# A change to a kernel

A Trainium2 kernel in raw Bass. Each change is traced through the code before it is run; then its result is given, and at the end why.

## The inputs

From the reference program:

~~~python
D_MODEL = 1024
BATCH = 1
SEQ = 256
DEPTH = 2
N_MIXERS = 4
EPS = 1e-6
Q_BLOCK = 128
CHUNK = 128
MLA_HEADS = 8
MLA_NOPE = 128
MLA_ROPE = 64
MLA_V = 128
MLA_Q_LORA = 384
MLA_KV_LORA = 256
ROPE_THETA = 10000.0
DIFF_HEADS = 8
DIFF_HD = D_MODEL // (2 * DIFF_HEADS)
MLSTM_HEADS = 8
MLSTM_QK = D_MODEL // 2 // MLSTM_HEADS
MLSTM_V = D_MODEL // MLSTM_HEADS
RET_HEADS = D_MODEL // 256
RET_QK = 256
RET_V = 2 * D_MODEL // RET_HEADS
FFN_HIDDEN = 2816
CONV_W = 3
DEPTH_2 = 1
HEAD_DIM = 64
MOBA_HEADS = 8
MOBA_BLOCK = 256
MOBA_TOPK = 3
DSA_HEADS = 8
DSA_MAX_TOPK = 256
IDX_HEADS = 8
IDX_DIM = 64
N_GROUPS = 4
EXPERTS_PER_GROUP = 8
N_EXPERTS = N_GROUPS * EXPERTS_PER_GROUP
EXPERT_TOPK = 2
EXPERT_FF = 512
DISPATCH_BLOCK = 256
Q_CHUNK = 128
RMS_EPS = 1e-6
NEG = -1e30
MOBA_WIDTH = MOBA_HEADS * HEAD_DIM
DSA_WIDTH = DSA_HEADS * HEAD_DIM
IDX_SCALE = (IDX_HEADS * IDX_DIM) ** -0.5
IN_COLS = sum(IN_SIZES)
SPLIT_POINTS = tuple(int(v) for v in np.cumsum(IN_SIZES)[:-1])
def setup_inputs(seed=0):
    out = dict(first_inputs(seed))
    for name, value in second_inputs(seed + 1).items():
        if name != "x":
            out[name + "_2"] = value
    return out
def setup_inputs(seed=0):
    import zlib
    import numpy as np
    out = dict(_drawn_inputs(seed))
    spreads = {}
    factors = {'ffn_conv_b': 3.262,
     'diff_subln_g': 3.859,
     'g_mix_2': 4.96,
     'g_ffn_2': 4.033,
     'b_group_2': 8.0,
     'b_expert_2': 8.0,
     'g_final_2': 2.836}
    for name, (base, spread) in spreads.items():
        noise = np.random.default_rng([zlib.crc32(name.encode()), seed]).standard_normal(out[name].shape)
        drawn = base * np.exp(spread * noise) if base else spread * noise
        out[name] = __import__('jax').numpy.asarray(drawn.astype(out[name].dtype))
    for name, factor in factors.items():
        out[name] = (out[name] * factor).astype(out[name].dtype)
    return out
~~~

## The kernel

This version passes the check below. Parts that the changes do not touch are left out, as marked.

~~~python
from contextlib import ExitStack
import numpy as np
import concourse.bass as bass
from concourse import mybir
F32 = mybir.dt.float32
F32R = mybir.dt.float32r
I32 = mybir.dt.int32
ALU = mybir.AluOpType
ACT = mybir.ActivationFunctionType
AX = mybir.AxisListType.X
P = 128
S = 256
NT = S // P
D = 1024
KT = D // P
# ... lines 16 to 21 left out
HD = 64
HD_SCALE = float(HD) ** -0.5
# ... lines 24 to 29 left out
NE, EF = 32, 512
NG, EPG = 4, 8
CAP = 64
ROUNDS = S // CAP
NP = NE // 2
PIECE = 2048
RING = 4
# ... lines 37 to 40 left out
TURN_PAIRS = 4
C_ID, C_TRI, C_ONE, C_IOTA = 0, 128, 256, 384
C_DIST = 448
C_CAUS = C_DIST + NT * S
C_COS = C_CAUS + NT * S
C_SIN = C_COS + NT * HD
C_END = C_SIN + NT * HD
# ... lines 48 to 68 left out
def plan():
# ... lines 70 to 141 left out
    for name, n in [("x3", 4), ("x4", 4), ("qi", 4), ("row", 1), ("qa", 2), ("qi_t", 2),
# ... lines 143 to 159 left out
    for name, n in [
# ... lines 161 to 163 left out
        ("gates", 8), ("pa", 2), ("pb", 2), ("wout", 4), ("end", 0),
# ... lines 165 to 168 left out
def build(nc, A, cst, out):
    G, A_, BANK, TURNS, W = plan()
    ctx = ExitStack()
    with ctx:
        def sb(name, shape, dt=F32):
            return ctx.enter_context(nc.sbuf_tensor(name, shape, dt))
        def sem(name):
            return ctx.enter_context(nc.semaphore(name))
        bank = [ctx.enter_context(nc.psum_tensor(f"bank{b}", [P, 512], F32)) for b in range(8)]
        with nc.sbuf_tensor("raw", [P, RING, PIECE], F32) as raw, \
# ... lines 179 to 193 stand in the diff
        xspare = sb("xspare", [P, 2 * HALF])
        hh, hl = sb("hh", [P, 4, S], F32R), sb("hl", [P, 4, S], F32R)
# ... lines 196 to 201 stand in the diff
        def r3(ap, **k):
            return ap.rearrange("p (a b) -> p a b", **k)
        qT, kT = r3(view(0, 2048), b=S), r3(view(2048, 2048), b=S)
        vtok = r3(view(4096, 2048), b=D)
        otok = r3(view(6144, 2048), b=D)
        sc_sb = view(8192, 2048).rearrange("p (c j t k) -> p c j t k", c=2, j=2, t=NT)
        rt = r3(view(8192, 1024), b=512)
        qrT = r3(view(9216, 1024), b=S)
        rr = r3(view(10240, 1024), b=512)
        pT = view(10240, 1024).rearrange("p (c k q) -> p c k q", c=2, k=NT)
        krT = view(11264, 256)
        mla_rr = r3(view(6144, 1024), b=512)
        scratch = view(11520, 128)
        pr_sb = xn[:, :, :].rearrange("p a (b c) -> p (a b) c", c=NT * S)
        def prob(hd, j, maps, t, k0=0, n=S):
            return pr_sb[:, (maps * hd + j) % 4, t * S + k0:t * S + k0 + n]
        def duo(x, j, t, k0=0, n=S):
            i = (2 * x + j) % 6
            at = S * t + k0
            return pr_sb[:, i, at:at + n] if i < 4 else gpost[:, 512 * (i - 4) + at:512 * (i - 4) + at + n]
        cqn, ckvn = r3(view(0, 2 * QL), b=QL), r3(view(2048, NT * KVL), b=KVL)
        krr = r3(view(4096, NT * P), b=P)
        cq, ckv = (xh[:, 0:3], xl[:, 0:3]), (xh[:, 3:5], xl[:, 3:5])
        qaT, kaT = r3(view(0, 1024), b=S), r3(view(1024, 1024), b=S)
# ... lines 226 to 231 stand in the diff
        tanh_of = [view(4096, 2048), view(0, 2048)]
        diag = r3(view(7168, NT * P), b=P)
# ... lines 234 to 244 stand in the diff
        lg = r3(view(10432, NT * 36), b=36)
        rb = view(10504, 512)
        gpair = r3(view(11016, NT * 2), b=2)
        gslot = view(11020, 1)
        xT = r3(view(4096, 2048), b=S)
        flag = sb("flag", [P, 1], I32)
        wi, top8 = sb("wi", [P, NT, 8]), sb("top8", [P, NT, 8])
        ss_o, rs_o = sb("ss_o", [P, 16]), sb("rs_o", [P, 16])
        w4, g_top, g_first = rb[:, 0:4], rb[:, 4:6], rb[:, 6:8]
        r_minus, r_sums, r_scale = rb[:, 8:12], rb[:, 12:16], rb[:, 16:18]
        top_of, two_of = r3(rb[:, 32:48], b=8), r3(rb[:, 48:64], b=8)
        g_hot, g_not, g_exp = (r3(rb[:, 64 + 8 * n:72 + 8 * n], b=NG) for n in range(3))
        e_of, e_left, e_exp = (r3(rb[:, 128 + 64 * n:192 + 64 * n], b=NE) for n in range(3))
        bank_full = [sem(f"bank_full{b}") for b in range(8)]
        bank_moved = [sem(f"bank_moved{b}") for b in range(8)]
        arrived, second_half = [sem(f"arrived{c}") for c in range(SLOTS)], sem("second_half")
        slots_used = sem("slots_used")
        piece_here = [sem(f"piece_here{b}") for b in range(RING)]
        high_ready, low_ready, pieces_used = sem("high_ready"), sem("low_ready"), sem("pieces_used")
        x_high = sem("x_high")
        gpre_here, gpost_here = sem("gpre_here"), sem("gpost_here")
        s_const, s_tables, s_rows, s_x, s_gains, s_mla = (
            sem(n) for n in ("s_const", "s_tables", "s_rows", "s_x", "s_gains", "s_mla"))
        vec = sem("vec")
        h_ready, h_squares = sem("h_ready"), sem("h_squares")
        eps_set, sums_ready, guessed = sem("eps_set"), sem("sums_ready"), sem("guessed")
        xn_ready, scales_ready = sem("xn_ready"), sem("scales_ready")
        down_squares = sem("down_squares")
        post_squares = sem("post_squares")
        neg_max, exped, probs = sem("neg_max"), sem("exped"), sem("probs")
        pair_squares, logged = sem("pair_squares"), sem("logged")
        o_ready, scored, diag_ready = sem("o_ready"), sem("scored"), sem("diag_ready")
        rectified, gate_scaled = sem("rectified"), sem("gate_scaled")
        lam_dots, lam_exps = sem("lam_dots"), sem("lam_exps")
        up_full, centre, conv_done = sem("up_full"), sem("centre"), sem("conv_done")
# ... lines 280 to 289 stand in the diff
        last_added, last_squares, last_sums, gained = (
            sem(n) for n in ("last_added", "last_squares", "last_sums", "gained"))
        out_ready, stored = [sem(f"out_ready{t}") for t in range(NT)], sem("stored")
        def full(eng, g):
            eng.wait_ge(bank_full[BANK[g]], TURNS[g] + 1)
        def moved(eng, g):
            eng.wait_ge(bank_moved[BANK[g]], TURNS[g] + 1)
        tail = [(W["end"] - RING + x) % RING for x in range(RING)]
        pairs_of = [ring[:, 2 * x:2 * x + 2, :].rearrange("p a n -> p (a n)") for x in range(RING // 2 + PARTS)]
# ... lines 299 to 308 left out
        def have(eng, j, x, four):
            for e in range(2):
                c, turn = slot_of(j, x, e)
                eng.wait_ge(arrived[c], 48 * four + (16 * turn + 16))
        ident = cs[:, C_ID:C_ID + P]
        caus = r3(cs[:, C_CAUS:C_CAUS + NT * S], b=S)
        dist = r3(cs[:, C_DIST:C_DIST + NT * S], b=S)
        cos = r3(cs[:, C_COS:C_COS + NT * HD], b=HD)
        sin = r3(cs[:, C_SIN:C_SIN + NT * HD], b=HD)
# ... lines 318 to 326 left out
        def _(sp):
# ... lines 328 to 342 left out
            def pre_gains(n, src):
                if n:
                    sp.wait_ge(xn_ready, 4 * n)
                sp.dma_start(gpre[:, :], src.partition_broadcast(P)).then_inc(gpre_here, 16)
            def post_gains(n, src):
# ... lines 348 to 351 left out
                sp.dma_start(gpost[:, :], src.partition_broadcast(P)).then_inc(gpost_here, 16)
            for t in range(NT):
                sp.dma_start(h[:, t, :], A["x"][0, t * P:t * P + P, :]).then_inc(s_x, 16)
            sp.dma_start(cs[:, C_ID:C_ID + P], cst[:, C_ID:C_ID + P]).then_inc(s_const, 16)
# ... lines 356 to 359 left out
            sp.dma_start(cs[:, P:], cst[:, P:]).then_inc(s_tables, 16)
            sp.dma_start(gpost[:, 0:QL], A["mla_q_norm_g"][0].partition_broadcast(P)).then_inc(s_mla, 16)
            sp.dma_start(gpost[:, QL:QL + KVL], A["mla_kv_norm_g"][0].partition_broadcast(P)).then_inc(s_mla, 16)
# ... lines 363 to 443 left out
            def four_pairs(i, four, begins=False, ends=False):
                for j in range(TURN_PAIRS):
                    for x, name in enumerate(["w1_2", "w3_2", "w2_2"]):
                        w = A[name][0].rearrange("e (p k) n -> p e (k n)", p=P)
                        for e in range(2):
# ... lines 449 to 451 left out
                            elif e == 0:
                                sp.wait_ge(slots_used, 12 * four + (3 * j + x - SLOTS // 2 + 1))
                            if ends and j == TURN_PAIRS - 1 and x == 2:
                                continue
                            sp.dma_start(slots[c].unsqueeze(1), w[:, bass.ds(8 * i + (2 * j + e), 1), :]).then_inc(arrived[c], 16)
                if ends:
                    for a, done in enumerate((arrived, [second_half] * SLOTS)):
                        for e in range(2):
                            c = slot_of(j, 2, e)[0]
                            sp.dma_start(slots[c][:, a * HALF:a * HALF + HALF].unsqueeze(1),
                                         w[:, bass.ds(8 * i + (2 * j + e), 1), a * HALF:a * HALF + HALF]).then_inc(done[c], 16)
# ... lines 463 to 466 left out
            sp.wait_ge(flag_ready, 1)
# ... lines 468 to 472 left out
            for n in range(2):
                for t in range(NT):
                    sp.wait_ge(out_ready[t], n + 1)
                    sp.dma_start(out[0, t * P:t * P + P, 512 * n:512 * n + 512],
                                 xn[:, t, 512 * n:512 * n + 512]).then_inc(stored, 16)
            sp.wait_ge(stored, 32 * NT)
        @block.gpsimd
        def _(pool):
            def lows(p, n=PIECE, turn=0):
                pool.wait_ge(high_ready, p + 1 + TURN * turn)
                pool.tensor_tensor(low[:, p % PARTS, 0:n], raw[:, p % RING, 0:n], high[:, p % PARTS, 0:n],
                                   ALU.subtract).then_inc(low_ready, 1)
# ... lines 485 to 497 left out
        def _(pe):
# ... lines 499 to 509 left out
            def product(out_, a, b, start, stop):
                first = pe.matmul(out_, a[0], b[0], start=start, stop=False)
                pe.matmul(out_, a[0], b[1], start=False, stop=False)
                return first, pe.matmul(out_, a[1], b[0], start=False, stop=stop)
            def transposes(g, blocks):
                b = begin(g)
                at = 0
# ... lines 517 to 540 left out
            def by_token(g0, p0, x, k_counts, widths, order=None, k_from=0, k_all=None, x_from=0):
# ... lines 542 to 545 left out
                for n, ks in enumerate(k_counts):
# ... lines 547 to 549 left out
                    for ct in sorted(cols, key=lambda ct: group[ct]):
                        c, t = ct
                        at = sum(widths[:c])
                        if k0 == 0:
                            begin(group[ct])
                        for k in range(ks):
                            k_tile(k0 + k)
                            first, ins = product(bank[BANK[group[ct]]][:, 0:widths[c]],
# ... lines 558 to 565 left out
            def by_feature(g, ws, x, kt):
                b = begin(g)
                for n, w in enumerate(ws):
                    for k in range(kt):
                        k_tile(k)
                        first, ins = product(b[:, n * S:n * S + S], [y[:, k] for y in w], [y[:, k, :] for y in x],
# ... lines 572 to 574 left out
            def square_out(name, p0, x, first=0, n=None):
                blocks = x[0].shape[1]
                by_token(G[name], p0 + first, x, [2] * (n or blocks // 2), [512, 512], lambda c, t: 2 * t + c,
                         2 * first, blocks)
            def attention(name, q_of, k_of, values, by_tokens, ready, beside=None):
                heads, maps = STAGES[name]
                sc, tr, ou = A_[name]
                for s in range(heads + 3):
# ... lines 583 to 608 left out
                    if s >= 3:
                        hd = s - 3
                        moved(pe, tr[hd])
                        if by_tokens:
                            b = bank[BANK[ou[hd]]] if hd % 2 else begin(ou[hd])
                            for t in range(NT):
                                at = S * (hd % 2) + t * P
# ... lines 616 to 618 left out
                        else:
# ... lines 620 to 622 left out
                            at = 64 * (hd % 2) if m == 64 else 0
# ... lines 624 to 713 left out
            def ffn(l):
                b = W[f"ffn{l}"]
                n0 = l * FT
                def up(p, j, turn=0):
                    pe.wait_ge(low_ready, p + 1 + TURN * turn)
                    w = [y[:, p % PARTS, :].rearrange("p (k a n) -> p k a n", a=2, n=P) for y in (high, low)]
                    for a in range(2):
                        for k in range(KT):
                            k_tile(k)
                            first, ins = product(bank[j % 4][:, a * S:a * S + S], [y[:, k, a, :] for y in w],
# ... lines 724 to 727 left out
                def down(p, j, n, turn=0, start=False, stop=False):
                    pe.wait_ge(low_ready, p + 1 + TURN * turn)
                    w = parts(p, 2, D)
                    for x in range(2):
                        pe.wait_ge(hid_ready, n + (n0 + 1 + x))
                        for t in range(NT):
                            for hf in range(2):
                                first, ins = product(bank[4 + 2 * t + hf][:, :],
# ... lines 736 to 826 left out
            for hd in range(8):
                b = begin(G["index"] + hd)
                at = 64 * (hd % 2)
# ... lines 830 to 868 left out
            for s in range(steps + 3):
# ... lines 870 to 899 left out
                if 2 <= s < steps + 2:
                    x = s - 2
                    pe.wait_ge(probs, att_done[0] + x + 1)
                    for j in range(2):
                        b = begin(tr[x, j])
                        for k in range(NT):
                            for t in range(NT):
                                ins = pe.transpose(b[:, k * S + t * P:k * S + t * P + P],
                                                   duo(x, j, t, k * P, P), ident)
# ... lines 909 to 921 left out
            for m in range(4):
                moved(pe, G["pb"] + m)
                by_token(G["hyb_o"], W["wout"] + m, ((xh[:, 4:8], xl[:, 4:8]), (hh, hl))[m // 2], [2], [512, 512],
                         lambda c, t: 2 * t + c, 2 * m, KT, x_from=4 * (m // 2))
            pe.wait_ge(s_gains, 16 * 5)
            pe.wait_ge(s_tables, 16)
            for t in range(NT):
                for q in range(2):
                    pe.wait_ge(xn_ready, 4 * 5 + 2 * t + q + 1)
                    transposes((G["x5b"] if t else G["x5"]) + q, [xn[:, t, P * k:P * k + P] for k in range(4 * q, 4 * q + 4)])
                b = begin(G["router1"] if t else G["router"])
                for k in range(KT):
                    if k % 4 == 0:
                        moved(pe, (G["x5b"] if t else G["x5"]) + k // 4)
                    ins = pe.matmul(b[:, 0:NG + NE], xT[:, k, t * P:t * P + P], wr[:, k, :], start=k == 0, stop=k == KT - 1)
                end(ins, G["router1"] if t else G["router"])
            b = begin(G["pos"])
            keep_clock(12, b, hl)
            pe.wait_ge(mask_ready, 1)
            tri, one = cs[:, C_TRI:C_TRI + P], cs[:, C_ONE:C_ONE + P]
            pe.matmul(b[:, 0:NE], tri, mask[:, 0, :], start=True, stop=True)
            pe.matmul(b[:, NE:2 * NE], one, mask[:, 0, :], start=True, stop=False)
            pe.matmul(b[:, NE:2 * NE], tri, mask[:, 1, :], start=False, stop=True)
# ... lines 945 to 975 stand in the diff
                pe.wait_ge(y_low, 1 + hf + 2 * n)
                for t in range(NT):
                    for x, y in enumerate((yh, yl)):
                        ins = pe.matmul(bank[4 + 2 * t + hf][:, :], selT[:, odd, t, :], y[:, 512 * hf:512 * hf + 512],
# ... lines 980 to 1015 stand in the diff
                        have(pe, j, 2, four)
                    elif k == 2 and by_halves:
                        pe.wait_ge(second_half, 32)
                    for hf in range(2):
                        for e in range(2):
                            ins = pe.matmul(bank[1 + hf][CAP * e:CAP * e + CAP, :], hidT[:, k, CAP * e:CAP * e + CAP],
                                            rows_of(j, 2, e, k, D)[:, 512 * hf:512 * hf + 512],
                                            start=k == 0, stop=k == 3)
                        if k == 3:
                            ins.then_inc(y_full, 1)
                if last:
# ... lines 1027 to 1033 stand in the diff
                    for j in range(TURN_PAIRS):
                        pair(base + TURN_PAIRS * i + j, j, fours + i)
# ... lines 1036 to 1042 stand in the diff
                pe.wait_ge(flag_ready, 1)
                return pe.value_load(flag[0:1, 0:1], min_val=0, max_val=1)
            over = one_round(0, 0, first=True, behind=overflow)
            with pe.If(over):
                with pe.Fori(1, ROUNDS) as r:
                    pe.wait_ge(last_added, 4 * r)
                    one_round(r * NP, r * (NP // TURN_PAIRS))
        @block.scalar
        def _(act):
            ready = [0]
            def high_of(p, n=PIECE, turn=0):
# ... lines 1054 to 1056 left out
                act.activation(high[:, p % PARTS, 0:n], raw[:, p % RING, 0:n], ACT.Copy).then_inc(high_ready, 1)
            def split(last):
                while ready[0] <= min(last, W["end"] - 1):
                    high_of(ready[0], WIDTH[ready[0]])
                    ready[0] += 1
            def squares(dst, src, junk, done, scale=1.0):
                act.activation(junk, src, ACT.Square, scale=scale, accum_out=dst).then_inc(done, 1)
            def h_sums(site, dst=16, junk=None):
                for t in range(NT):
# ... lines 1066 to 1069 left out
                    squares(st[:, t:t + 1], h[:, t, :], xn[:, t, :] if junk is None else view(junk + D * t, D), h_squares)
                act.wait_ge(h_squares, 2 * site + 2)
                guess(st[:, dst:dst + 2], st[:, 0:2], D)
            def guess(dst, sums, width):
                act.activation(dst, sums, ACT.Abs_reciprocal_sqrt, bias=eps_t[:, 0:1],
                               scale=1.0 / width).then_inc(guessed, 1)
# ... lines 1076 to 1079 left out
            def copy(g, dst, src, func=ACT.Copy, scale=1.0):
                full(act, g)
                act.activation(dst, src, func, scale=scale).then_inc(bank_moved[BANK[g]], 1)
            def high_part(g, dst, src, scale=1.0):
                full(act, g)
                act.activation(dst, src, ACT.Copy, scale=scale).then_inc(x_high, 1)
            def high_tiles(name, order, n, first=0, scale=1.0):
                for x, (t, q) in enumerate(order):
                    g = G[name] + x
                    high_part(g, xh[:, first + n * q:first + n * q + n, t * P:t * P + P],
# ... lines 1090 to 1195 left out
            def tile(n, b, par, under_conv, under_inner):
                act.wait_ge(up_full, 1 + n)
                for a in range(2):
                    act.activation(fbuf[b][a], bank[b][:, a * S:a * S + S], ACT.Identity,
                                   bias=par(3, a), scale=par(1, a)).then_inc(centre, 1)
                under_conv()
                act.wait_ge(conv_done, 1 + n)
                act.activation(bank[b][:, 0:S], fbuf[b][0], ACT.Square, scale=0.044715 ** 0.5).then_inc(g_squared, 1)
                under_inner()
                act.wait_ge(g_inner, 1 + n)
                act.activation(bank[b][:, S:2 * S], fbuf[b][2], ACT.Tanh, scale=(2 / np.pi) ** 0.5).then_inc(tanhed, 1)
# ... lines 1207 to 1236 left out
            def two_heads(g, name):
                copy(g, view(512 * int(name[1]) + 2048 * (name[0] == "k"), 512), bank[BANK[g]][:, :],
                     scale=HD_SCALE if name[0] == "k" else 1.0)
# ... lines 1240 to 1255 left out
            def head_out(g, hd, b):
                if hd % 2:
                    full(act, g)
                    for x in range(4):
                        at = 2 * (hd - 1) + x
# ... lines 1261 to 1264 left out
                    act.activation(r, ss_o[:, 2 * hd - 2:2 * hd + 2], ACT.Ln, bias=eps_t[:, 0:1],
                                   scale=1.0 / P).then_inc(logged, 1)
                    act.wait_ge(logged, hd // 2 + 1)
                    act.activation(r, r, ACT.Exp, scale=-0.5).then_inc(guessed, 1)
# ... lines 1269 to 1305 left out
            for s in range(steps + 3):
                c = s % 2
                split(W["vb"] + (used[s - 1] if s else 0) + 3)
                if s < steps:
                    act.wait_ge(neg_max, heads_done[0] + s + 1)
                    for j in range(2):
                        for t in range(NT):
                            act.activation(duo(s, j, t), sc_sb[:, c, j, t, :], ACT.Exp, bias=att[:, 1, c, j, t:t + 1],
                                           scale=-1.0, accum_out=att[:, 2, c, j, t:t + 1]).then_inc(exped, 1)
# ... lines 1315 to 1317 left out
                if s == 1:
                    for t in range(NT):
                        copy(G["vb"] + t, vb[:, t, :], bank[BANK[G["vb"] + t]][:, :], scale=st[:, 28 + t:29 + t])
                for n in GATES.get(s - 1, []):
                    act.wait_ge(gate_scaled, n + 1)
                    g = G[f"g{n}"]
                    act.activation(tanh_of[n // 4][:, 512 * (n % 4):512 * (n % 4) + 512], bank[BANK[g]][:, :], ACT.Tanh,
                                   scale=0.5).then_inc(bank_moved[BANK[g]], 1)
# ... lines 1326 to 1336 left out
            for m in range(4):
                g = G["pb"] + m
                act.wait_ge(gate_scaled, 8 + m + 1)
                act.activation(mixed[0][m // 2][:, 2 * (m % 2):2 * (m % 2) + 2, :].rearrange("p a b -> p (a b)"),
                               bank[BANK[g]][:, :], ACT.Copy, scale=0.5).then_inc(x_high, 1)
            split(W["end"])
            for t in range(NT):
                act.wait_ge(h_ready, 2 * 4 + t + 1)
                squares(st[:, t:t + 1], h[:, t, :], view(2048 + D * t, D), h_squares)
                if t:
                    act.wait_ge(h_squares, 2 * 5 + 2)
                    guess(st[:, 16:18], st[:, 0:2], D)
                for q in range(2):
                    g = (G["x5b"] if t else G["x5"]) + q
# ... lines 1351 to 1357 stand in the diff
                act.activation(g_exp[:, t, :], lg[:, t, 0:NG], ACT.Exp, bias=r_minus[:, t:t + 1],
                               accum_out=r_sums[:, t:t + 1]).then_inc(logits_exp, 1)
                act.activation(e_exp[:, t, :], e_of[:, t, :], ACT.Exp,
                               bias=r_minus[:, 2 + t:3 + t]).then_inc(logits_exp, 1)
            def pair(n):
                act.wait_ge(h1_full, 1 + n)
                act.activation(silu, bank[0][:, :], ACT.Silu).then_inc(silu_ready, 1)
                act.wait_ge(hidT_full, 1 + n)
                act.activation(hidT.rearrange("p a b -> p (a b)"), bank[0][:, :], ACT.Copy).then_inc(hidT_ready, 1)
                for hf in range(2):
                    act.wait_ge(y_full, 2 * n + (1 + hf))
                    act.activation(yh[:, 512 * hf:512 * hf + 512], bank[1 + hf][:, :], ACT.Copy).then_inc(y_high, 1)
            act.wait_ge(flag_ready, 1)
            over = act.value_load(flag[0:1, 0:1], min_val=0, max_val=1)
            with act.Fori(0, NP) as i:
                pair(i)
            with act.If(over):
                with act.Fori(NP, ROUNDS * NP) as n:
                    pair(n)
# ... lines 1377 to 1383 left out
            guess(st[:, 16:18], st[:, 18:20], D)
            act.wait_ge(gained, 5)
            for hf in range(2):
                x = xn[:, 1, 512 * hf:512 * hf + 512]
                act.activation(x, x, ACT.Copy, scale=st[:, 17:18]).then_inc(out_ready[1], 1)
        @block.vector
        def _(dve):
            steps = [0]
            def link(ins):
                steps[0] += 1
                ins.then_inc(vec, 1)
                dve.wait_ge(vec, steps[0])
            def refined(dst, src, width=D, n=2):
                v2, a = ([st[:, at + x:at + x + 1] for x in range(n)] for at in (32, 48))
# ... lines 1398 to 1400 left out
                link(ins)
# ... lines 1402 to 1412 left out
            def blocks(ap, n):
                return ap[:, 0:n * P].rearrange("p (a b) -> p a b", b=P)
# ... lines 1415 to 1443 left out
            def x_gained(name, site):
                dve.wait_ge(gpre_here, 16 * (site + 1))
                for t, q in HALVES:
                    dve.wait_ge(*((h_ready, 2 * (site - 1) + t + 1) if site else (s_x, 32)))
                    x = slice(512 * q, 512 * q + 512)
                    dve.tensor_tensor(xn[:, t, x], h[:, t, x], gpre[:, x], ALU.mult).then_inc(xn_ready, 1)
# ... lines 1450 to 1477 left out
            def rope(g, t, nh, moves, off=0):
# ... lines 1479 to 1484 left out
                scale = st[:, 28 + t:29 + t]
# ... lines 1486 to 1556 left out
            for t in range(NT):
                dve.scalar_tensor_tensor(cqn[:, t, :], bank[BANK[g + t]][:, 0:QL], st[:, 20 + t:21 + t],
                                         gpost[:, 0:QL], ALU.mult, ALU.mult).then_inc(bank_moved[BANK[g + t]], 1)
# ... lines 1560 to 1607 left out
            def tile(n, b, par):
# ... lines 1609 to 1627 left out
                dve.tensor_tensor(hl[:, b, :], u[1], hh[:, b, :], ALU.subtract).then_inc(hid_ready, 1)
            def ffn(l):
                for j in range(6):
                    tile(l * FT + j, j % 4, lambda w, a: convT[:, l, w, a, j:j + 1])
                with dve.Fori(0, 2) as i:
                    dve.tensor_copy(cpar[:, :, :, :], convT[:, l, :, :, bass.ds(8 * i + 6, 8)]).then_inc(params_set, 1)
# ... lines 1634 to 1649 left out
            def outputs_scaled(m):
# ... lines 1651 to 1655 left out
                dve.tensor_tensor(otok[:, :, S * m:S * m + S].rearrange("p t (j d) -> p j t d", d=P),
                                  bank[BANK[g]][:, :].rearrange("p (j t d) -> p j t d", j=2, t=NT),
                                  spread(r3(r, b=NT), 2, NT, P), ALU.mult).then_inc(bank_moved[BANK[g]], 1)
# ... lines 1659 to 1742 left out
            for s in range(duos + 4):
                c = s % 2
                if s < duos:
# ... lines 1746 to 1748 left out
                    for j in range(2):
                        g = sc[s, j]
                        full(dve, g)
                        dve.scalar_tensor_tensor(sc_sb[:, c, j], mask_, factor, bank[BANK[g]][:, :].rearrange(
                            "p (t k) -> p t k", t=NT), ALU.mult, ALU.subtract).then_inc(bank_moved[BANK[g]], 1)
# ... lines 1754 to 1757 left out
                for n in GATES.get(s - 1, []):
# ... lines 1759 to 1761 left out
                    dve.tensor_tensor(x, x, scale_row.unsqueeze(1).to_broadcast([P, 2, S]), ALU.mult).then_inc(gate_scaled, 1)
# ... lines 1763 to 1778 left out
            for m in range(4):
# ... lines 1780 to 1784 left out
                link(dve.scalar_tensor_tensor(x, tanh_of[1][:, 512 * m:512 * m + 512], 1.0, x, ALU.add, ALU.mult))
# ... lines 1786 to 1788 left out
            for t in range(NT):
# ... lines 1790 to 1798 left out
                for q in range(2):
                    src, gain = (y.rearrange("p (d k) -> p k d", k=KT)[:, 4 * q:4 * q + 4, :] for y in (h[:, t, :], gpre[:, :]))
                    dve.tensor_tensor(blocks(xn[:, t, 512 * q:512 * q + 512], 4), src, gain, ALU.mult).then_inc(xn_ready, 1)
            dve.memset(two_of, 3e38)
            dve.tensor_scalar(w4, cs[:, C_IOTA:C_IOTA + NG], -1.0, float(NG), ALU.mult, ALU.add)
            dve.wait_ge(h_squares, 2 * 5 + 2)
            refined(st[:, 16:18], st[:, 0:2])
            dve.tensor_copy(st[:, 22:24], st[:, 16:18]).then_inc(row_scale, 1)
# ... lines 1807 to 1812 left out
            link(dve.tensor_reduce(g_top, lg[:, :, 0:NG], AX, ALU.max))
            for t in range(NT):
                ins = dve.scalar_tensor_tensor(g_hot[:, t, :], lg[:, t, 0:NG], g_top[:, t:t + 1], w4, ALU.is_equal, ALU.mult)
            link(ins)
            link(dve.tensor_reduce(g_first, g_hot, AX, ALU.max))
            link(dve.tensor_tensor(g_not, g_hot, spread(g_first, NT, NG), ALU.not_equal))
            for t in range(NT):
                ins = dve.scalar_tensor_tensor(e_of[:, t, :].rearrange("p (g e) -> p g e", g=NG),
                                               g_not[:, t, :].unsqueeze(2).to_broadcast([P, NG, EPG]), NEG,
                                               lg[:, t, NG:].rearrange("p (g e) -> p g e", g=NG), ALU.mult, ALU.add)
            link(ins)
            for t in range(NT):
                ins = dve.max(top_of[:, t, :], e_of[:, t, :])
            link(ins)
            link(dve.tensor_copy(two_of[:, :, 0:2], top_of[:, :, 0:2]))
            for t in range(NT):
                ins = dve.match_replace(e_left[:, t, :], two_of[:, t, :], e_of[:, t, :], -3e38)
            link(ins)
# ... lines 1831 to 1836 stand in the diff
            link(dve.scalar_tensor_tensor(posm, bank[BANK[g]][:, 0:2 * NE].rearrange("p (t e) -> p t e", t=NT), 1.0, mask,
                                          ALU.add, ALU.mult))
            link(dve.tensor_scalar(posm, posm, -1.0, None, ALU.add))
# ... lines 1840 to 1872 stand in the diff
                                      yh[:, 512 * hf:512 * hf + 512], ALU.subtract).then_inc(y_low, 1)
            def added(n0):
                for n, (t, hf) in enumerate(HALVES):
                    dve.wait_ge(moe_full, n0 + (n + 1))
# ... lines 1877 to 1888 stand in the diff
            link(dve.tensor_tensor(r_scale, r_scale, r_sums[:, 0:2], ALU.mult))
            link(dve.reciprocal(r_scale, r_scale))
# ... lines 1891 to 1898 stand in the diff
            added(0)
            with dve.If(over):
                with dve.Fori(1, ROUNDS) as r:
# ... lines 1902 to 1909 stand in the diff
            dve.wait_ge(gpost_here, 5 * 16)
            dve.wait_ge(last_added, 4)
            for n, (t, hf) in enumerate(HALVES):
                dve.tensor_tensor(xn[:, t, 512 * hf:512 * hf + 512], h[:, t, 512 * hf:512 * hf + 512],
                                  gpost[:, 512 * hf:512 * hf + 512], ALU.mult).then_inc(gained, 1)
            sums = st[:, 2:6].rearrange("p (t h) -> p t h", h=2)
            dve.wait_ge(last_squares, 4)
            dve.tensor_tensor(st[:, 18:20], sums[:, :, 0], sums[:, :, 1], ALU.add).then_inc(last_sums, 1)
# ... lines 1918 to 1921 left out
            for hf in range(2):
                x = xn[:, 0, 512 * hf:512 * hf + 512]
# ... lines 1924 to 1928 left out
def kernel(**inputs):
# ... lines 1930 to 1938 left out
    cst = nc.dram_tensor("constants", (P, C_END), F32, kind="ExternalInput").ap()
    out = nc.dram_tensor("out", (1, S, D), F32, kind="ExternalOutput").ap()
# ... lines 1941 to 1943 left out
~~~

## The check

Each version is built for the chip and then run in the instruction-level simulator with its race detector on. The run must end, and the outputs must be finite and agree with the reference within bounds. A version can fail by a data race, a semaphore race, a deadlock, NaN or inf, wrong values, a read of memory that it has not written, or a refusal by the build. The simulator fills memory that was never written with NaN and refuses most reads of bytes that still belong to an earlier tile.

## Change 1, to the kernel above

~~~diff
--- before.py
+++ after.py
@@ -179,15 +179,22 @@
                 nc.sbuf_tensor("parts", [P, PARTS, 2, PIECE], F32R) as both:
             high, low = both[:, :, 0, :], both[:, :, 1, :]
         ring = sb("ring", [P, 3 * RING, HALF])
+        with nc.sbuf_tensor("tables_r", [P, C_END], F32R) as tables_r:
+            pass
         cs = sb("cs", [P, C_END])
         prow = sb("prow", [P, 5, P])
         subT = sb("subT", [P, 1])
         convT = sb("convT", [P, 2, 4, 2, FT])
-        gpre, gpost = sb("gpre", [P, D]), sb("gpost", [P, D])
+        with nc.sbuf_tensor("gains_r", [P, D], F32R) as gains_r:
+            pass
+        gpre = sb("gpre", [P, D])
+        gpost = sb("gpost", [P, D])
         wr = sb("wr", [P, KT, NG + NE])
         br = sb("br", [P, NG + NE])
         lamp = sb("lamp", [P, 4, HD])
         h = sb("h", [P, NT, D])
+        with nc.sbuf_tensor("rows_r", [P, NT, D], F32R) as rows_r:
+            pass
         xn = sb("xn", [P, NT, D])
         with nc.sbuf_tensor("xh", [P, KT, S], F32R) as xh, nc.sbuf_tensor("xl", [P, KT, S], F32R) as xl:
             pass
@@ -196,6 +203,8 @@
         st = sb("st", [P, 64])
         eps_t = sb("eps_t", [P, 9])
         att = sb("att", [P, 4, 2, 2, 2])
+        with nc.sbuf_tensor("room_r", [P, 11648], F32R) as room_r:
+            pass
         room = sb("room", [P, 11648])
         def view(at, n):
             return room[:, at:at + n]
@@ -226,6 +235,8 @@
         qbT, kbT = r3(view(2048, 1024), b=S), r3(view(3072, 1024), b=S)
         va, vb = r3(view(6144, 1024), b=512), r3(view(7168, 1024), b=512)
         qiT, kiT = qrT, krT
+        with nc.sbuf_tensor("score_r", [P, NT, S], F32R) as score_r:
+            pass
         score = sb("score", [P, NT, S])
         selm = r3(prow[:, 0:4, :].rearrange("p a b -> p (a b)"), b=S)
         work = [score[:, :, :], selm]
@@ -234,11 +245,15 @@
         scale_row = lamp[:, :, :].rearrange("p a b -> p (a b)")
         fbuf = [[view((3 * b + x) * S, S) for x in range(3)] for b in range(4)]
         cpar = view(24 * S, 64).rearrange("p (a b c) -> p a b c", a=4, b=2)
-        XgT = r3(view(0, KT * P), b=P)
-        hid = view(1024, EF)
-        silu = view(1536, EF)
-        hidT = r3(view(2048, EF), b=P)
-        Sel = view(2560, NT * 2 * CAP).rearrange("p (t e c) -> p t e c", t=NT, e=2)
+        XgT = [r3(view(2 * KT * P * b, 2 * KT * P), b=2 * P) for b in range(2)]
+        hid = view(4096, EF)
+        silu = view(4608, EF)
+        hidT = r3(view(5120, EF), b=P)
+        Sel = [y.rearrange("p (t e c) -> p t e c", t=NT, e=4) for y in (
+            view(5632, NT * 4 * CAP), score[:, :, :].rearrange("p a b -> p (a b)"))]
+        Sel_r = [y.rearrange("p (t e c) -> p t e c", t=NT, e=4) for y in (
+            room_r[:, 5632:5632 + NT * 4 * CAP], score_r[:, :, :].rearrange("p a b -> p (a b)"))]
+        row_high = [gains_r[:, :], tables_r[:, C_DIST:C_DIST + D]]
         selT = sb("selT", [P, 2, NT, P], F32R)
         yh, yl = (y[:, :, :].rearrange("p a b -> p (a b)") for y in (hh, hl))
         gate, posm, mask = (r3(view(10240 + 64 * n, NT * NE), b=NE) for n in range(3))
@@ -280,10 +295,10 @@
         conv_step, g_squared, g_inner, tanhed, g_half, hid_high, hid_ready = (
             sem(n) for n in ("conv_step", "g_squared", "g_inner", "tanhed", "g_half", "hid_high", "hid_ready"))
         params_set, ffn_full = sem("params_set"), sem("ffn_full")
-        rows_scaled, row_scale, maxima, logits_exp, mask_ready, flag_ready = (
-            sem(n) for n in ("rows_scaled", "row_scale", "maxima", "logits_exp", "mask_ready", "flag_ready"))
-        sel_ready, xg_full, xg_ready, h1_full, h3_full, silu_ready, hidden_ready = (
-            sem(n) for n in ("sel_ready", "xg_full", "xg_ready", "h1_full", "h3_full", "silu_ready", "hidden_ready"))
+        rows_split, rows_high, row_scale, maxima, logits_exp, mask_ready, flag_ready = (
+            sem(n) for n in ("rows_split", "rows_high", "row_scale", "maxima", "logits_exp", "mask_ready", "flag_ready"))
+        gates_put, sel_ready, xg_full, xg_ready, h1_full, h3_full, silu_ready, hidden_ready = (
+            sem(n) for n in ("gates_put", "sel_ready", "xg_full", "xg_ready", "h1_full", "h3_full", "silu_ready", "hidden_ready"))
         hidT_full, hidT_ready, selT_full, selT_ready, y_full, y_high, y_low, pos_step, moe_full = (
             sem(n) for n in ("hidT_full", "hidT_ready", "selT_full", "selT_ready", "y_full", "y_high", "y_low",
                              "pos_step", "moe_full"))
@@ -945,31 +960,32 @@
             pe.matmul(b[:, 2 * NE:3 * NE], one, mask[:, 0, :], start=True, stop=False)
             end(pe.matmul(b[:, 2 * NE:3 * NE], one, mask[:, 1, :], start=False, stop=True), G["pos"])
             moved(pe, G["pos"])
-            pe.wait_ge(rows_scaled, NT)
-            def gather(n, first=0, last=KT, frees=0):
-                if first == 0:
-                    pe.wait_ge(sel_ready, 1 + n)
+            pe.wait_ge(rows_split, NT)
+            def gather(half, at, first, last, sel, b=2, frees=0):
                 for k in range(first, last):
-                    for t in range(NT):
-                        ins = pe.matmul(bank[2 + k // 4][:, P * (k % 4):P * (k % 4) + P],
-                                        xn[:, t, P * k:P * k + P], Sel[:, t].rearrange("p e c -> p (e c)"),
-                                        start=t == 0, stop=t == NT - 1)
-                        if k == 0 and t == 0 and frees:
-                            ins.then_inc(slots_used, frees)
-                    if k == 3 and first == 0 and frees:
-                        pe.wait_ge(selT_ready, n)
-                    if k % 4 == 3:
+                    for x in range(2):
+                        for t in range(NT):
+                            row = (row_high[t], rows_r[:, t, :])[x][:, P * (at + k):P * (at + k) + P]
+                            ins = pe.matmul(bank[b + k // 2][:, 2 * P * (k % 2):2 * P * (k % 2) + 2 * P], row,
+                                            Sel_r[sel][:, t].rearrange("p e c -> p (e c)"),
+                                            start=x == 0 and t == 0, stop=x == 1 and t == NT - 1)
+                            if k == 0 and x == 0 and t == 0 and frees:
+                                ins.then_inc(slots_used, frees)
+                    if k % 2:
                         ins.then_inc(xg_full, 1)
-            def select_transposed(n):
-                pe.wait_ge(xg_ready, 2 + 2 * n)
+            def select_transposed(n, j, last):
+                pe.wait_ge(xg_ready, (2 if last else 4) + 2 * n)
+                pe.wait_ge(gates_put, 1 + n)
+                mine = Sel[j // 2 % 2]
                 for e in range(2):
                     for t in range(NT):
-                        ins = pe.matmul(bank[3][CAP * e:CAP * e + CAP, 0:2], Sel[:, t, e, :], gpair[:, t, :],
+                        ins = pe.matmul(bank[3][CAP * e:CAP * e + CAP, 0:2], mine[:, t, 2 * (j % 2) + e, :], gpair[:, t, :],
                                         start=t == 0, stop=t == NT - 1)
                         if e == 0 and t == 0:
                             ins.then_inc(slots_used, 1)
                 for t in range(NT):
-                    ins = pe.transpose(bank[3][:, P * (1 + t):P * (2 + t)], Sel[:, t].rearrange("p e c -> p (e c)"), ident)
+                    ins = pe.transpose(bank[3][:, P * (1 + t):P * (2 + t)],
+                                       mine[:, t, 2 * (j % 2):2 * (j % 2) + 2, :].rearrange("p e c -> p (e c)"), ident)
                 ins.then_inc(selT_full, 1)
             def scatter(n, hf, odd, start=False, stop=False):
                 pe.wait_ge(y_high, 1 + hf + 2 * n)
@@ -980,36 +996,38 @@
                                         start=start and x == 0, stop=stop and x == 1)
                     if stop:
                         ins.then_inc(moe_full, 1)
-            def pair(n, j, four, first=False, opens=False, last=False, start=False, by_halves=False):
-                pe.wait_ge(xg_ready, 1 + 2 * n)
+            def pair(n, j, four, first=False, opens=False, last=False, gathers=True, start=False, by_halves=False):
+                pe.wait_ge(xg_ready, 2 + 2 * n)
                 for x, done in enumerate((h1_full, h3_full)):
                     if x and not opens:
                         for hf in range(2):
                             scatter(n - 1, hf, (j - 1) % 2, start=start)
                     for k in range(KT):
-                        if k == 4 and x == 0:
-                            pe.wait_ge(xg_ready, 2 + 2 * n)
+                        if k == 4 and x == 0 and j % 2 == 0:
+                            pe.wait_ge(xg_ready, 4 + 2 * n)
                         if k == 0:
                             have(pe, j, x, four)
                         for e in range(2):
-                            ins = pe.matmul(bank[x][CAP * e:CAP * e + CAP, :], XgT[:, k, CAP * e:CAP * e + CAP],
+                            ins = pe.matmul(bank[x][CAP * e:CAP * e + CAP, :], XgT[j // 2 % 2][:, k, P * (j % 2) + CAP * e:P * (j % 2) + CAP * e + CAP],
                                             rows_of(j, x, e, k, EF), start=k == 0, stop=k == KT - 1)
                             if k == 0 and e == 0 and x == 0 and not first:
                                 ins.then_inc(slots_used, 1)
                     ins.then_inc(done, 1)
                     if x == 0:
-                        select_transposed(n)
-                if not last:
-                    gather(n + 1, 0, 6, frees=1)
+                        select_transposed(n, j, last)
+                if gathers:
+                    pe.wait_ge(sel_ready, (4 if j % 2 == 0 else 3) + n)
+                    gather(n + 2, 4 * (j % 2), 0, 2, (j // 2 + 1) % 2, frees=1)
                 pe.wait_ge(hidden_ready, 1 + n)
                 for k in range(4):
                     ins = pe.transpose(bank[0][:, P * k:P * k + P], hid[:, P * k:P * k + P], ident)
-                    if k == 0 and last:
+                    if k == 0 and not gathers:
                         ins.then_inc(slots_used, 1)
                 ins.then_inc(hidT_full, 1)
-                if not last:
-                    gather(n + 1, 6, KT)
-                    pe.wait_ge(xg_ready, 3 + 2 * n)
+                if gathers:
+                    pe.wait_ge(selT_ready, 1 + n)
+                    gather(n + 2, 4 * (j % 2), 2, 4, (j // 2 + 1) % 2)
+                    pe.wait_ge(xg_ready, 5 + 2 * n)
                 pe.wait_ge(hidT_ready, 1 + n)
                 for k in range(4):
                     if k == 0:
@@ -1027,7 +1045,9 @@
                     for hf in range(2):
                         scatter(n, hf, j % 2, stop=True)
             def one_round(base, fours, first=False, behind=None):
-                gather(base)
+                pe.wait_ge(sel_ready, 2 + base)
+                gather(base, 0, 0, 4, 0)
+                gather(base + 1, 4, 0, 4, 0, b=4)
                 for j in range(TURN_PAIRS):
                     pair(base + j, j, fours, first=first and j == 0, opens=j == 0, start=j == 1)
                 with pe.Fori(1, NP // TURN_PAIRS - 1) as i:
@@ -1036,7 +1056,7 @@
                 over = behind() if behind else None
                 for j in range(TURN_PAIRS):
                     i = NP // TURN_PAIRS - 1
-                    pair(base + (TURN_PAIRS * i + j), j, fours + i, last=j == TURN_PAIRS - 1,
+                    pair(base + (TURN_PAIRS * i + j), j, fours + i, last=j == TURN_PAIRS - 1, gathers=j < 2,
                          by_halves=first and j == TURN_PAIRS - 1)
                 return over
             def overflow():
@@ -1351,7 +1371,7 @@
                     copy(g, xT[:, 4 * q:4 * q + 4, t * P:t * P + P], bank[BANK[g]][:, :].rearrange("p (a b) -> p a b", b=P))
             act.wait_ge(row_scale, 1)
             for t in range(NT):
-                act.activation(xn[:, t, :], xn[:, t, :], ACT.Copy, scale=st[:, 16 + t:17 + t]).then_inc(rows_scaled, 1)
+                act.activation(row_high[t], xn[:, t, :], ACT.Copy, scale=st[:, 16 + t:17 + t]).then_inc(rows_high, 1)
             load_table(ACT.Exp)
             act.wait_ge(maxima, 1)
             for t in range(NT):
@@ -1831,6 +1851,10 @@
             dve.tensor_scalar(mask, e_left, -2e38, None, ALU.is_le).then_inc(mask_ready, 1)
             dve.tensor_scalar(r_minus[:, 0:2], g_top, -1.0, None, ALU.mult)
             dve.tensor_scalar(r_minus[:, 2:4], top_of[:, :, 0], -1.0, None, ALU.mult).then_inc(maxima, 1)
+            for t in range(NT):
+                dve.wait_ge(rows_high, t + 1)
+                dve.scalar_tensor_tensor(rows_r[:, t, :], xn[:, t, :], st[:, 16 + t:17 + t],
+                                         row_high[t], ALU.mult, ALU.subtract).then_inc(rows_split, 1)
             dve.wait_ge(mask_ready, 1)
             g = G["pos"]
             full(dve, g)
@@ -1840,33 +1864,35 @@
             dve.tensor_reduce(st[:, 25:26], bank[BANK[g]][:, 2 * NE:3 * NE], AX, ALU.max).then_inc(bank_moved[BANK[g]], 1)
             moved(dve, g)
             dve.tensor_scalar(flag[:, :], st[:, 25:26], CAP + 0.5, None, ALU.is_gt).then_inc(flag_ready, 1)
-            iota = cs[:, C_IOTA:C_IOTA + CAP].unsqueeze(1).to_broadcast([P, 2, CAP])
-            def select(n, i, gates=True):
-                if gates:
-                    dve.tensor_copy(gpair, gate[:, :, bass.ds(2 * i, 2)])
+            iota = cs[:, C_IOTA:C_IOTA + CAP].unsqueeze(1).to_broadcast([P, 4, CAP])
+            def select(i, sel):
                 for t in range(NT):
-                    ins = dve.tensor_tensor(Sel[:, t], iota, posm[:, t, bass.ds(2 * i, 2)].unsqueeze(2).to_broadcast(
-                        [P, 2, CAP]), ALU.is_equal)
-                ins.then_inc(sel_ready, 1)
-            def take(n):
+                    dve.tensor_tensor(Sel_r[sel][:, t], iota, posm[:, t, bass.ds(2 * i, 4)].unsqueeze(2).to_broadcast(
+                        [P, 4, CAP]), ALU.is_equal).then_inc(sel_ready, 1)
+            def gates_of(i):
+                return dve.tensor_copy(gpair, gate[:, :, bass.ds(2 * i, 2)])
+            def take(n, half, into, b=2):
                 for q in range(2):
                     dve.wait_ge(xg_full, 1 + q + 2 * n)
-                    dve.tensor_copy(XgT[:, 4 * q:4 * q + 4, :], blocks(bank[2 + q], 4)).then_inc(xg_ready, 1)
-            def pair(n, i, odd, last=False):
+                    dve.tensor_copy(XgT[into][:, 4 * half + 2 * q:4 * half + 2 * q + 2, :],
+                                    bank[b + q][:, :].rearrange("p (a c) -> p a c", a=2)).then_inc(xg_ready, 1)
+            def pair(n, i, j, gathers=True, last=False):
                 dve.wait_ge(selT_full, 1 + n)
                 for e in range(2):
                     dve.tensor_copy(gslot[CAP * e:CAP * e + CAP], bank[3][CAP * e:CAP * e + CAP, e:e + 1])
-                dve.tensor_copy(selT[:, odd].rearrange("p a b -> p (a b)"), bank[3][:, P:3 * P]).then_inc(selT_ready, 1)
+                dve.tensor_copy(selT[:, j % 2].rearrange("p a b -> p (a b)"), bank[3][:, P:3 * P]).then_inc(selT_ready, 1)
                 if not last:
-                    select(n + 1, i + 1)
+                    gates_of(i + 1).then_inc(gates_put, 1)
+                if gathers and j % 2 == 0:
+                    select(i + 2, (j // 2 + 1) % 2)
                 dve.wait_ge(h3_full, 1 + n)
                 dve.wait_ge(silu_ready, 1 + n)
                 dve.wait_ge(selT_ready, 1 + n)
                 dve.scalar_tensor_tensor(hid.rearrange("p (k d) -> p d k", k=4), silu.rearrange("p (d k) -> p d k", k=4),
                                          gslot, bank[1][:, :].rearrange("p (d k) -> p d k", k=4), ALU.mult,
                                          ALU.mult).then_inc(hidden_ready, 1)
-                if not last:
-                    take(n + 1)
+                if gathers:
+                    take(n + 2, j % 2, (j // 2 + 1) % 2)
                 for hf in range(2):
                     dve.wait_ge(y_high, 1 + hf + 2 * n)
                     dve.tensor_tensor(yl[:, 512 * hf:512 * hf + 512], bank[1 + hf][:, :],
@@ -1877,12 +1903,12 @@
                     x = h[:, t, 512 * hf:512 * hf + 512]
                     dve.tensor_tensor(x, x, bank[4 + 2 * t + hf][:, :], ALU.add).then_inc(last_added, 1)
             def one_round(base):
-                with dve.Fori(0, NP // 2 - 1) as i:
-                    for odd in range(2):
-                        pair(base + 2 * i + odd, 2 * i + odd, odd)
-                pair(base + (NP - 2), NP - 2, 0)
-                pair(base + (NP - 1), NP - 1, 1, last=True)
-            select(0, 0, gates=False)
+                with dve.Fori(0, NP // 4 - 1) as i:
+                    for j in range(4):
+                        pair(base + 4 * i + j, 4 * i + j, j)
+                for j in range(4):
+                    pair(base + (NP - 4 + j), NP - 4 + j, j, gathers=j < 2, last=j == 3)
+            select(0, 0)
             dve.wait_ge(logits_exp, 4)
             link(dve.tensor_tensor(e_exp, e_exp, mask, ALU.mult))
             link(dve.tensor_reduce(r_scale, e_exp, AX, ALU.add))
@@ -1891,8 +1917,9 @@
             for t in range(NT):
                 ins = dve.tensor_scalar(gate[:, t, :], e_exp[:, t, :], r_scale[:, t:t + 1], None, ALU.mult)
             link(ins)
-            link(dve.tensor_copy(gpair, gate[:, :, 0:2]))
-            take(0)
+            gates_of(0).then_inc(gates_put, 1)
+            for half in range(2):
+                take(half, half, 0, 2 + 2 * half)
             dve.wait_ge(flag_ready, 1)
             over = dve.value_load(flag[0:1, 0:1], min_val=0, max_val=1)
             one_round(0)
@@ -1902,8 +1929,10 @@
                     dve.tensor_scalar(posm, posm, -float(CAP), None, ALU.add).then_inc(pos_step, 1)
                     dve.wait_ge(pos_step, r)
                     dve.wait_ge(last_added, 4 * r)
-                    select(r * NP, 0)
-                    take(r * NP)
+                    select(0, 0)
+                    gates_of(0).then_inc(gates_put, 1)
+                    for half in range(2):
+                        take(r * NP + half, half, 0, 2 + 2 * half)
                     one_round(r * NP)
                     added(4 * r)
                     dve.wait_ge(last_added, 4 * r + 4)
~~~

### Trace

1. Hunks in order.
   - Allocation: closed tensors `tables_r`, `gains_r`, `rows_r`, `room_r` and `score_r` (F32R) precede `cs`, `gpre`, `xn`, `room` and `score`.
   - Views: two `XgT` buffers, moved `hid`, `silu`, `hidT`, two `Sel` buffers with `Sel_r`, and `row_high`.
   - Semaphores: `rows_scaled` becomes `rows_split` and `rows_high`; `gates_put` is new.
   - PE: `gather` makes four k tiles of 256 columns in two banks. `select_transposed`, `pair` and `one_round` get new counts; the opening gather also uses banks 4 and 5.
   - ACT: writes `row_high[t]` and increments `rows_high`.
   - DVE: writes `rows_r`; `select` covers four experts, `gates_of` is separate, and `take`, `pair`, `one_round` and the overflow round change.

2. Allocation. Each closed tensor has the byte size of the one opened next: C_END = 448+512+512+128+128 = 1728 for both `tables_r` and `cs`, 1024 for `gains_r` and `gpre`, 2048 for `rows_r` and `xn`. The space is released before the permanent tensor is opened, so the peak does not grow, and the two names cover the same bytes. The order `gpre`, then `gpost` is kept.

3. Room map. `XgT[0]` is 0..2048, `XgT[1]` 2048..4096, `hid` 4096..4608, `silu` 4608..5120, `hidT` 5120..5632, `Sel[0]` 5632..6144. `gate`, `posm` and `mask` start at 10240. `xT` covers 4096..6144: is PE still reading it when DVE writes `Sel[0]`? The router product feeds `lg`, which feeds `mask`, and DVE also does `full(dve, g)` for `pos`, which PE fills after the router; closed. ACT's junk squares at 2048..4096 come before DVE's `wait_ge(h_squares, 12)`; closed. Whether a weight slot lies in `room` is in omitted lines.

4. Row split. ACT writes `row_high[0]` over `gpre`. DVE read `gpre` for the four products with `xn_ready`; PE waits on each before its transposes, and ACT's `copy(g, xT...)` waits for those banks. So the reads have finished. `row_high[1]` is `cs` columns 448..1472, exactly `dist` and `caus`, whose printed uses belong to attention. `ident`, `tri`, `one` and `iota` end at 448 and survive; `cos` begins at 1472.
   DVE waits `rows_high >= t+1`, reads `xn[:, t]` and writes the same bytes elementwise as `rows_r`. Is PE still transposing `xn`? ACT has already waited for the filled x5 banks, so no. PE waits `rows_split >= 2`, which also follows both ACT writes. There is no cycle: `row_scale` and `maxima` are incremented before DVE waits on `rows_high`. The value is high plus (x·scale − high), while selection entries 0 and 1 are exact, so F32R loses little. Both matmul operands are F32R, produced by ACT or DVE with F32R outputs.

5. `sel_ready`. `select` gives 2. The opening one gives 2; PE waits 2+base. Pair 0 selects, giving 4; PE waits 4+0, and pair 1 waits 3+1 = 4. Pair 2 gives 6 and waits 6. Pair 12 gives 16 and waits 16. Pairs 14 and 15 do neither. A round totals 16, so round 1 opens with 18 = 2+16. Expert slices: pair 0 selects ds(4,4), pair 10 ds(24,4), pair 12 ds(28,4), ending at 32. Good.

6. Sel reuse. In pair n, even j, DVE overwrites the buffer of pairs n−2 and n−1. Its last reader is `select_transposed(n-1)`, and DVE has passed `selT_full >= 1+n`; the Trainium skill says that matmuls start and complete in program order. The current pair reads `Sel[j // 2 % 2]`, the other buffer. Reading it through F32 `Sel` gives the same bits of 0.0 or 1.0.

7. `gates_put`. One opening increment, then 15 from pairs 0..14, makes 16 a round. Pair n waits 1+n: 1 at 0, 16 at 15, 17 at the first pair of round 1. `gates_of(i+1)` overwrites `gpair` only after `selT_full >= 1+n`. The first copy follows `link(ins)` on `gate`.

8. `xg_full` and `xg_ready`. Two opening gathers give 4 and 14 further ones 28, total 32 = 2·NP. `take(0)` waits 1, 2; `take(1)` waits 3, 4; pair 0's `take(2)` waits 5, 6; pair 13's `take(15)` waits 31, 32; round 1 begins at 33.
   Pair 0 starts at `xg_ready` 2 and reaches k = 4 at 4. Pair 1 needs 4. Pair 2 starts at 6 and reaches k = 4 at 8, the count after pair 1. Pair 14 needs 30 and then 32; pair 15 needs 32 throughout. Column blocks agree: bank b+k//2 at 256·(k%2) goes to tile 4·half+2q onward.

9. Does `XgT` get overwritten early? Pair n takes into the buffer last read by pair n−1, after `h3_full >= 1+n`. Opening uses buffer 0, pairs 0 and 1 fill 1, pairs 2 and 3 fill 0; the next trip's j = 0 reads 0. Closed.

10. Bank 2. Gather tiles 0..1 follow `scatter(n-1)`, whose `y_high` and `y_low` waits cover both readers of the previous y. In an opening pair the earlier gather in bank 2 has been taken (`xg_ready >= 2+2n`). Before y goes into bank 2, PE waits `xg_ready >= 5+2n`: 5 at pair 0, the first copy of `take(2)`. At pair 13 that is 31, available.

11. Bank 3. `select_transposed` waits 4+2n, which is every take through pair n−1. For the last pair 2+30 = 32, and no further take exists. Gather tiles 2..3 wait `selT_ready >= 1+n`, whose increment is on the last of DVE's three reads, and DVE is strict FIFO. Pair 15 writes bank 3 after pair 14's `hidden_ready`, which DVE reaches after waiting `selT_ready >= 15`.

12. Banks 4 and 5. The opening gather uses them. Are earlier results unread? The x5 transposes reach `xT`, and PE waits `moved` for them before the router products; router results reach `lg`, then `mask_ready`, which PE waited on; hybrid output reached `h` before `xn_ready`; `moved(pe, G["pos"])` covers pos. `select_transposed(0)` waits `xg_ready >= 4`, so both are copied before the first scatter in pair 1 with `start=True`. In round r PE first waits `last_added >= 4*r`.

13. Hang check. In pair n DVE puts `selT_ready`, gates and Sel before waiting `h3_full`. PE reaches h3 needing y of n−1, gathers two tiles, waits `hidden_ready`, transposes, and gathers tiles 2..3 with `selT_ready` already given. DVE then takes, PE passes 5+2n, and ACT's counts are unchanged. `slots_used` still gets three marks a pair, except that the very first pair has no h1 mark: h1 start, select start, and gather or, when `gathers` is false, the hid transpose. For pair 14 that is `if k == 0 and not gathers`. No cycle appears.

14. Overflow. `select(0, 0)` follows the `pos_step` wait and `last_added >= 4*r`; `take(r*NP+half)` and the counts of steps 5, 7 and 8 advance by 16 or 32 as PE expects.

15. No fault is found. The riskiest accesses are the opening gather into banks 4 and 5, closed by `pe.wait_ge(xg_ready, (2 if last else 4) + 2 * n)`, and `row_high[0]` over `gpre`, closed by the x5 bank waits. What remains open is the omitted slot layout. The forecast is that the version passes.

Verdict before the run: it passes the check (chance of passing: 86 in 100).

### Result

The version read memory that it had not written, or went out of bounds.

~~~text
RuntimeError: Attempt to read data for sbuf tensor room (id: 32) accessed memory that's potentially conflicting with
  - room_r (line 206, 
~~~

## Trying a fix

The message says that a read through `room` met bytes held by `room_r`; the cut text names no instruction. In `select`, DVE writes `Sel_r[0]` as `room_r` columns 5632..6144. `select_transposed` then reads those bytes as `mine = Sel[j // 2 % 2]`, a view of `room`, after `xg_ready` and `gates_put`. Equal bits do not help: the bytes belong to the tensor that wrote them. `Sel[1]` repeats the slip with `score` and `score_r`. The repair can give the F32 gate products and transposes a selection written through an F32 tensor, while the gather keeps F32R. Reading `Sel_r` there would mix F32R with F32 `gpair` and `ident`. One pair needs 256 columns with the lifetime of `gpair`, so `gates_of` can write them. Columns 11264..11520 held `krT`, which is finished; they likely have no later use.

~~~diff
--- before.py
+++ after.py
@@ -250,6 +250,5 @@
         silu = view(4608, EF)
         hidT = r3(view(5120, EF), b=P)
-        Sel = [y.rearrange("p (t e c) -> p t e c", t=NT, e=4) for y in (
-            view(5632, NT * 4 * CAP), score[:, :, :].rearrange("p a b -> p (a b)"))]
+        Sel = view(11264, NT * 2 * CAP).rearrange("p (t e c) -> p t e c", t=NT, e=2)
         Sel_r = [y.rearrange("p (t e c) -> p t e c", t=NT, e=4) for y in (
             room_r[:, 5632:5632 + NT * 4 * CAP], score_r[:, :, :].rearrange("p a b -> p (a b)"))]
@@ -977,8 +976,7 @@
                 pe.wait_ge(xg_ready, (2 if last else 4) + 2 * n)
                 pe.wait_ge(gates_put, 1 + n)
-                mine = Sel[j // 2 % 2]
                 for e in range(2):
                     for t in range(NT):
-                        ins = pe.matmul(bank[3][CAP * e:CAP * e + CAP, 0:2], mine[:, t, 2 * (j % 2) + e, :], gpair[:, t, :],
+                        ins = pe.matmul(bank[3][CAP * e:CAP * e + CAP, 0:2], Sel[:, t, e, :], gpair[:, t, :],
                                         start=t == 0, stop=t == NT - 1)
                         if e == 0 and t == 0:
@@ -986,5 +984,5 @@
                 for t in range(NT):
                     ins = pe.transpose(bank[3][:, P * (1 + t):P * (2 + t)],
-                                       mine[:, t, 2 * (j % 2):2 * (j % 2) + 2, :].rearrange("p e c -> p (e c)"), ident)
+                                       Sel[:, t].rearrange("p e c -> p (e c)"), ident)
                 ins.then_inc(selT_full, 1)
             def scatter(n, hf, odd, start=False, stop=False):
@@ -1870,5 +1868,9 @@
                     dve.tensor_tensor(Sel_r[sel][:, t], iota, posm[:, t, bass.ds(2 * i, 4)].unsqueeze(2).to_broadcast(
                         [P, 4, CAP]), ALU.is_equal).then_inc(sel_ready, 1)
+            iota_pair = cs[:, C_IOTA:C_IOTA + CAP].unsqueeze(1).to_broadcast([P, 2, CAP])
             def gates_of(i):
+                for t in range(NT):
+                    dve.tensor_tensor(Sel[:, t], iota_pair, posm[:, t, bass.ds(2 * i, 2)].unsqueeze(2).to_broadcast(
+                        [P, 2, CAP]), ALU.is_equal)
                 return dve.tensor_copy(gpair, gate[:, :, bass.ds(2 * i, 2)])
             def take(n, half, into, b=2):
~~~

PE now reads `Sel` and `gpair` through the tensor that wrote them. DVE rewrites both only after `selT_full`, and the `gates_put` increment follows both selection writes in DVE order, so no count changes. Other columns of `xn` and `cs` were read after writes to `rows_r` and `tables_r`, which points to a refusal by bytes. The risks are an omitted use of columns 11264..11520 and a second fault later in the experts; a pass is more likely than not. Chance of passing: 77 in 100.

The patched version passed the check.

The run confirms that giving the F32 products their own `Sel` ends the refusal; no chip ran it. The patch ends the refusal and adds no wait. It mends only what the check refuses: the gate products and transposes get the same zeros and ones as before, so it removes no fault that a chip would meet. It gives up 256 columns of `room` and has DVE compute each selection twice, once through `Sel_r` and once in `gates_of`. That columns 11264..11520 are free was a guess at left-out lines, which the pass supports. The hunks were not tested apart.

## Why change 1 failed

The rule stands in the check's text: most reads are refused while the bytes belong to an earlier tile, so ownership counts beside address and order. Before the change `Sel` was a view of `room`, written and read under that one name. On a chip both names are the same bytes, the entries are exactly 0 or 1, and PE waits on `sel_ready` before either read, so only the checker objects.

The trace in hindsight. Step 6 went wrong: "Reading it through F32 `Sel` gives the same bits of 0.0 or 1.0." The bits are indeed equal; the error was to take that as enough, although the check also tests which tensor owns the bytes. Step 2 prepared the error with "the two names cover the same bytes", taken as harmless. Tracing the write and the read of each selection to its tensor would have shown it. Step 4 met the same kind of alias, but there `row_high` and `rows_r` are each written and read under one name, so it held. Step 15 ranked the bank and `gpre` reuses as riskiest and passed over this alias.

Step 9 is also loose. "Last read by pair n−1" holds for even j; at odd j the target buffer was last read by pair n−2, which is earlier and equally safe. The patched version passed without touching those lines.

To carry over. When a change lays a second tensor of another dtype over the same bytes, list every write and read by the tensor it goes through, and check that each read uses the tensor that last wrote there. Where a reader needs the other dtype, one cure is to give it data written through a tensor of that dtype. Equal addresses and equal bits do not satisfy this simulator.
